# A change to a kernel

A Trainium2 kernel in raw Bass. Each change is traced through the code before it is run; then its result is given, and at the end why.

## The inputs

From the reference program:

~~~python
D_MODEL = 1024
BATCH = 1
SEQ = 512
DEPTH = 1
MLA_HEADS = 8
MLA_NOPE = 64
MLA_ROPE = 32
MLA_V = 64
MLA_Q_LORA = 512
MLA_KV_LORA = 256
DIL_HEADS = 8
DIL_HEAD_DIM = 64
DIL_PATTERNS = ((128, 1), (512, 4), (2048, 16))
DIL_WIDTH = DIL_HEADS * DIL_HEAD_DIM
MIX_WIDTH = MLA_HEADS * MLA_V + DIL_WIDTH
IN_COLS = MLA_Q_LORA + MLA_KV_LORA + MLA_ROPE + 3 * DIL_WIDTH
SPLITS = (MLA_Q_LORA,
          MLA_Q_LORA + MLA_KV_LORA,
          MLA_Q_LORA + MLA_KV_LORA + MLA_ROPE,
          MLA_Q_LORA + MLA_KV_LORA + MLA_ROPE + DIL_WIDTH,
          MLA_Q_LORA + MLA_KV_LORA + MLA_ROPE + 2 * DIL_WIDTH)
D_FF = 2816
CONV_WIDTH = 3
ROPE_THETA = 10000.0
EPS = 1e-6
Q_BLOCK = 128
NEG_INF = -1e30
DEPTH_2 = 2
MIX_WIDTH_2 = D_MODEL
DA_WIDTH = MIX_WIDTH_2 // 2
SC_WIDTH = MIX_WIDTH_2 // 4
LRU_WIDTH = MIX_WIDTH_2 - DA_WIDTH - SC_WIDTH
DA_HEAD_DIM = 64
DA_HEADS = DA_WIDTH // (2 * DA_HEAD_DIM)
NUM_BUCKETS = 32
MAX_DISTANCE = 128
SUBLN_EPS = 1e-5
SC_KERNEL = 3
def setup_inputs(seed=0):
    out = dict(first_inputs(seed))
    for name, value in second_inputs(seed + 1).items():
        if name != "x":
            out[name + "_2"] = value
    return out
def setup_inputs(seed=0):
    import zlib
    import numpy as np
    out = dict(_drawn_inputs(seed))
    spreads = {}
    factors = {'g_mix_norm': 5.883,
     'g_q_lat': 8.0,
     'g_kv_lat': 3.434,
     'g_mla_q_nope': 8.0,
     'g_mla_q_pe': 8.0,
     'g_mla_k_nope': 8.0,
     'g_mla_k_pe': 8.0,
     'g_dil_q': 8.0,
     'g_dil_k': 8.0,
     'b_conv': 4.054,
     'ffn1_norm_2': 4.244,
     'lam_k1_2': 5.199,
     'lam_k2_2': 8.0,
     'subln_gain_2': 20.081,
     'lru_conv_b_2': 113.392,
     'lru_ba_2': 200.0,
     'lru_bx_2': 200.0,
     'ffn2_norm_2': 6.284,
     'final_norm_2': 20.871,
     'lru_wa_2': 28.008,
     'lru_lambda_2': 25.312,
     'lru_conv_w_2': 8.0,
     'lru_wx_2': 8.0}
    for name, (base, spread) in spreads.items():
        noise = np.random.default_rng([zlib.crc32(name.encode()), seed]).standard_normal(out[name].shape)
        drawn = base * np.exp(spread * noise) if base else spread * noise
        out[name] = __import__('jax').numpy.asarray(drawn.astype(out[name].dtype))
    for name, factor in factors.items():
        out[name] = (out[name] * factor).astype(out[name].dtype)
    return out
~~~

## The kernel

This version passes the check below. Parts that the changes do not touch are left out, as marked.

~~~python
from contextlib import ExitStack
import math
import numpy as np
import concourse.bass as bass
from concourse import mybir
from concourse.alu_op_type import AluOpType as ALU
ACT = mybir.ActivationFunctionType
F32 = mybir.dt.float32
F32R = mybir.dt.float32r
I32 = mybir.dt.int32
P = 128
S = 512
D = 1024
DT = D // P
FF = 2816
FT = FF // P
HALF = FT // 2
UB = 16
LAYERS = 2
NEG = -1e30
TILE = S * 4
FFNS = ("c", "10", "20", "11", "21")
ADA_EARLY = 8
U_ADA = 24
HEADS = 16
Z_HOST = (6, 8, 10, 12, 18, 14, 16)
Z_UNITS = (6, 8, 10, 12, 14, 16)
IN2_ORDER = (0, 2, 4, 1, 3, 6, 7, 8, 5, 9, 10)
def ffn_units(f):
    names = []
    for i in range(HALF):
        names += [("gate" + f, i), ("up" + f, i)]
    return names + [("down" + f, 3 * c + part) for c in range(4) for part in range(3)]
def split_units():
    names = [("lat", n) for n in range(3)] + [("z", 18), ("qb", 0), ("qb", 1), ("kvb", 0)] + [("z", f) for f in Z_UNITS]
    names += [("wo", n) for n in range(4)]
    for f in FFNS:
        if f[0] == "2":
            names += [("in2" + f[1], n) for n in IN2_ORDER] + [("wout" + f[1], n) for n in range(4)]
        names += ffn_units(f)
    return names
UNITS = split_units()
UNIT = {name: n for n, name in enumerate(UNITS)}
N_QB, N_KVB, N_WO = UNIT["qb", 0], UNIT["kvb", 0], UNIT["wo", 0]
N_GATE, N_UP = UNIT["gatec", 0], UNIT["upc", 0]
ADA_AFTER = {("qb", 0): (8,), ("qb", 1): (9,), ("kvb", 0): (10,), ("z", 8): (11, 12),
             ("z", 10): (13, 14), ("z", 12): (15, 16), ("z", 14): (17, 18), ("z", 16): (19,)} | {("upc", 2 * n + 2): (20 + n,) for n in range(4)}
BY_DVE = tuple(range(ADA_EARLY, U_ADA))
EARLY = (4, 0, 5, 1, 6, 2, 7, 3)
def stream_order():
    out = []
    for name in UNITS:
        out.append(name)
        out += [("ada", a) for a in ADA_AFTER.get(name, ())]
    return out
STREAM = stream_order()
AT = {name: v for v, name in enumerate(STREAM)}
U_PAD = 0
def stored_order():
    out = [("ada", a) for a in range(ADA_EARLY, U_ADA)]
    out += [("lat", n) for n in range(3)] + [("qb", 0), ("qb", 1), ("kvb", 0)] + [("z", f) for f in Z_HOST]
    out += [("w_o", n) for n in range(4)]
    for f in FFNS:
        if f[0] == "2":
            out += [("in2" + f[1], n) for n in range(11)] + [("pad", f)] + [("w_out" + f[1], n) for n in range(4)]
        out += ffn_units(f)
    return out + [("pad", 0), ("pad", 1)]
STORED = {name: v for v, name in enumerate(stored_order())}
U_ALL = len(STORED)
def column_plan():
    at, n = {}, 0
    for name, w in (("c", 8), ("b_ada", 48), ("g_mix", 8), ("g_q_lat", 4), ("g_kv_lat", 2), ("g_q", 1),
                    ("g_k", 1), ("g_dq", 1), ("g_dk", 1), ("g_ffn", 8), ("w_conv0", 44), ("w_conv1", 44),
                    ("w_conv2", 44), ("b_conv", 44), ("final", 8), ("ffn1_0", 8), ("freq_dil", 1), ("freq_mla", 1)):
        at[name] = n
        n += w
    return at, n
def layer_plan():
    at, n = {}, 0
    for name, w in (("ffn1", 8), ("mix", 8), ("ffn2", 8), ("next", 8), ("subln", 1), ("sc_w", 6), ("lru_w", 8),
                    ("lru_b", 2), ("lambda", 2), ("ba", 2), ("bx", 2), ("lam", 4), ("lam_init", 1),
                    ("sub_scale", 1)):
        at[name] = n
        n += w
    return at, n
COL, NCOL = column_plan()
LCOL, NLCOL = layer_plan()
CONST = {name: n * P for n, name in enumerate(("ident", "ones", "perm64", "permq"))}
# ... lines 89 to 98 stand in the diff
C2 = float(np.round((TWO_PI - C1) * 2 ** 22) / 2 ** 22)
C3 = TWO_PI - C1 - C2
MAGIC = 1.5 * 2 ** 23
LOG_EXP = "natural_log_exp_and_others"
SUB_EPS = 1e-5
class Signals:
    def __init__(self, nc, ctx):
        self.nc, self.ctx = nc, ctx
        self.sems, self.count, self.value, self.built = {}, {}, {}, False
    def inc(self, kind, *step, by=1):
        if kind not in self.sems:
            self.sems[kind] = self.ctx.enter_context(self.nc.semaphore("s_" + kind))
        self.count[kind] = self.count.get(kind, 0) + by
        if self.built:
            assert self.value[step] == (kind, self.count[kind]), (kind, step)
        else:
            assert step not in self.value, step
            self.value[step] = (kind, self.count[kind])
        return self.sems[kind], by
    def land(self, kind, *step):
        return self.inc(kind, *step, by=16)
    def at(self, *step):
        if not self.built:
            return None, 0
        kind, v = self.value[step]
        return self.sems[kind], v
class Mute:
    def __getattr__(self, name):
        return self
    def __call__(self, *args, **kw):
        return self
def build(nc, wstream, ada_in, x_in, pos_in, cols_in, layer_in, const_in, strip_in, bucket_in, rel_in, lru_in, y_out):
    scratch = nc.dram_tensor("bias_by_distance", (8, 640), F32, kind="Internal").ap()
    strips_dram = nc.dram_tensor("bias_strips", (8, P, S), F32, kind="Internal").ap()
    with ExitStack() as ctx:
        sig = Signals(nc, ctx)
        inc, land, at = sig.inc, sig.land, sig.at
        top = [-(-nc.sbuf_base // 64) * 64]
        def place(name, shape, dt=F32, where=None):
            if where is None:
                where = top[0]
                top[0] += -(-int(np.prod(shape[1:])) * 4 // 32) * 32
                assert top[0] <= nc.sbuf_usable_end, name
            return nc.alloc_sbuf_tensor_at(name, shape, dt, offset=where)
        raw = [place(f"raw{s}", [P, UB, P]) for s in range(2)]
        whi = [place(f"whi{s}", [P, UB, P], F32R) for s in range(2)]
        wlo = [place(f"wlo{s}", [P, UB, P], F32R) for s in range(2)]
        x = place("x", [P, DT, S])
        ahi = place("ahi", [P, DT, S], F32R)
        alo = place("alo", [P, DT, S], F32R)
        big = top[0]
        hhi = place("hhi", [P, FT, S], F32R)
        hlo = place("hlo", [P, FT, S], F32R)
        def region(name, tile, shape, dt=F32):
            return place(name, shape, dt, big + int(tile * TILE))
        const = place("const", [P, len(CONST) * P])
        cols = place("cols", [P, NCOL])
        lc = [place(f"lc{l}", [P, NLCOL]) for l in range(LAYERS)]
        bd = [place(f"bd{l}", [P, 4, P]) for l in range(LAYERS)]
        mod = place("mod", [P, 48])
        gcol = place("gcol", [P, 16])
        small = place("small", [P, 16])
        own = place("own", [P, 8])
        sel = place("sel", [P, 250])
        gains = place("gains", [P, 4])
        lsmall = [place(f"lsmall{l}", [P, 32]) for l in range(LAYERS)]
        sq = [place(f"sq{s}", [P, S]) for s in range(2)]
        tmp = [place(f"tmp{s}", [P, S]) for s in range(4)]
        at_rstd = top[0]
        rstd = place("rstd", [P, S])
        stat = [place(f"stat{s}", [P, 16]) for s in range(4)]
        ps = ctx.enter_context(nc.psum_tensor("ps", [P, 8, S], F32))
        early = region("early", 0, [P, ADA_EARLY, UB, P])
        c32 = region("c32", 33.25, [P, DT, 32])
        part = [region(f"part{i}", 42 + 0.5 * i, [P, 2 * P]) for i in range(4)]
        lat_hi, lat_lo = region("lat_hi", 0, [P, 4, S], F32R), region("lat_lo", 4, [P, 4, S], F32R)
        zq, zk = region("zq", 0, [P, 4, S]), region("zk", 4, [P, 4, S])
        kpe = region("kpe", 8, [P, S])
        qn, qp, kn = region("qn", 17, [P, 4, S]), region("qp", 21, [P, 2, S]), region("kn", 4, [P, 4, S])
        qt, kt_ = region("qt", 9, [P, 8, S]), region("kt", 17, [P, 8, S])
# ... lines 179 to 233 left out
        def bank(b, m=P, n=S, lo=0):
# ... lines 235 to 280 left out
        def pe_program(pe):
# ... lines 282 to 419 left out
                    u, m = N_KVB, P
                    blocks = [(*kv_weights(kt, 1, P * t[1], m), kv_hi[:, kt, :], kv_lo[:, kt, :]) for kt in range(2)]
                if before(PROJECTED, t, 2):
                    pe.wait_ge(*at("tile", before(PROJECTED, t, 2)))
                pe.wait_ge(*at("lo", u))
                for n, (wh, wl, hi, lo) in enumerate(blocks):
                    pe.matmul(bank(b, m), wh, hi, start=(n == 0), stop=False)
                    pe.matmul(bank(b, m), wl, hi, start=False, stop=False)
                    ins = pe.matmul(bank(b, m), wh, lo, start=False, stop=(n == len(blocks) - 1))
                ins.then_inc(*(inc("unit", "unit", u) if t in UNIT_ENDS else inc("tile_mm", "tile_mm", t)))
            def statistics(t):
                n = NORMED.index(t)
                pe.wait_ge(*at("tile", t))
                if t == "pe":
                    ins = pe.matmul(bank(3), sel[0:96, SEL_PE:SEL_PE + P], sq[n % 2][0:96, :], start=False, stop=False)
                elif t[0] == "qn":
                    w = SEL_Z + 16 - 2 * t[1]
                    ins = pe.matmul(bank(3), sel[:, w:w + P], sq[n % 2][:], start=False, stop=False)
                elif t[0] == "qp":
                    w = SEL_P + 4 - 4 * t[1]
                    ins = pe.matmul(bank(3), sel[:, w:w + P], sq[n % 2][:], start=False, stop=(t[1] == 1))
                elif t[0] == "kn":
                    w = SEL_Z + 16 - 2 * t[1]
                    ins = pe.matmul(bank(2), sel[:, w:w + P], sq[n % 2][:], start=False, stop=(t[1] == 3))
                else:
                    w = SEL_Z + 16 - 2 * t[1]
                    pe.wait_ge(*at("sin", ("qp", 0)))
                    ins = pe.matmul(bank(7), sel[:, w:w + P], sq[n % 2][:], start=(t[1] == 0), stop=(t[1] == 7))
                ins.then_inc(*inc("stat", "stat", t))
            def turn(t):
                tile, rows, by, _, _ = source(t)
                n = TURNED.index(t)
                pe.wait_ge(*at("tile", t))
                if t == "pe":
                    pe.wait_ge(*at("turn_by"))
                    pe.wait_ge(*at("lat_lo", "q", 2))
                elif t[0] == "qp":
                    pe.wait_ge(*(at("sin", before(TURNED, t, 2)) if n >= 2 else at("lat_lo", "q", 3)))
                b = 6 + n % 2
                pe.matmul(bank(b, rows), turn_by[by][0:rows, 0:rows], tile, start=True, stop=True).then_inc(*inc("turned_t", "turned_t", t))
            def scale(t, b, *free):
                for step in free:
                    pe.wait_ge(*at(*step))
                if t == "rms":
                    pe.wait_ge(*at("r", "kv"))
                    ins = pe.matmul(bank(b), rows[:, 512:640], r_of["kv"][:], start=True, stop=True)
                elif t == "pe":
                    pe.wait_ge(*at("r", "q"))
                    ins = pe.matmul(bank(b, 96), rows_4[:, 192:288], r_of["q"][:], start=True, stop=True)
                elif t[0] == "qn":
                    ins = pe.matmul(bank(b), rows[:, P * t[1]:P * t[1] + P], r_of["q"][:], start=True, stop=True)
                elif t[0] == "qp":
                    ins = pe.matmul(bank(b), rows_4[:, P * t[1]:P * t[1] + P], r_of["q"][:], start=True, stop=True)
                elif t[0] == "kn":
                    pe.wait_ge(*at("r", "kv"))
                    ins = pe.matmul(bank(b), rows[:, P * t[1]:P * t[1] + P], r_of["kv"][:], start=True, stop=True)
                else:
                    pe.wait_ge(*at("r", "z"))
                    ins = pe.matmul(bank(b), rows[:, P * t[1]:P * t[1] + P], r_of["z"][:], start=True, stop=True)
                ins.then_inc(*inc("scale", "scale", t))
            def head_scores(h, *free):
                for step in free:
                    pe.wait_ge(*at(*step))
                pe.wait_ge(*at("head", ("kn", h // 2)))
                if h in (0, 2):
                    pe.wait_ge(*at("k_pe", h // 2))
                pe.wait_ge(*at("q_pe", h))
                if h > 0:
                    pe.wait_ge(*at("top", h - 1))
                for i in Q_ORDER:
                    b, off, _ = QAT[i]
                    ins = pe.matmul(ps[:, b, off:off + P * (i + 1)], qt[0:96, h, P * i:P * (i + 1)], kt_[0:96, h, 0:P * (i + 1)], start=True, stop=True)
                ins.then_inc(*inc("scores", "scores", h))
            def pair_scores(p, step):
                if step == 0:
                    pe.wait_ge(*at("head", ("z", p - 4)))
                    pe.wait_ge(*at("head", ("z", p)))
                    pe.wait_ge(*(at("pair_top", p - 1, 1) if p > 4 else at("top", 7)))
                else:
                    pe.wait_ge(*at("pair_top", p, 0))
                for e, i in MAP_STEP[step]:
                    b, off = MAP_AT[e, i]
                    lo, w = 64 * e, P * (i + 1)
                    ins = pe.matmul(ps[:, b, off:off + w], zq[lo:lo + 64, p - 4, P * i:w], zk[lo:lo + 64, p - 4, 0:w], start=True, stop=True)
                ins.then_inc(*inc("scores", "pair_scores", p, step))
            def head_values(h, *free):
                for step in free:
                    pe.wait_ge(*at(*step))
                pe.wait_ge(*(at("values_ok", h // 2) if h < 8 else at("tile", ("z", 8 + (h - 8) // 2))))
                if h:
                    pe.wait_ge(*at("turned", h - 1, 1))
                src = vt[:, h // 2, :] if h < 8 else zv[:, (h - 8) // 2, :]
                for j in range(4):
                    ins = pe.transpose(ps[:, 4, P * j:P * (j + 1)], src[:, P * j:P * (j + 1)], C("ident"))
                ins.then_inc(*inc("values", "values", h))
            def head_turn(h, banks):
                maps = E[h % 2] if h < 8 else E_pair[h // 2][h % 2]
                pe.wait_ge(*(at("exp", h) if h < 8 else at("norm", h)))
                for b in banks:
                    if b == 2:
                        pe.wait_ge(*at("turned", h, 0))
                    elif b == 1 and h % 2 == 0:
                        pe.wait_ge(*at("vtok", h))
                    else:
                        pe.wait_ge(*(at("turned", h - 1, 2 - b) if h else at("values_ok", 3)))
                    for j in range(4):
                        if KAT[j][0] == b:
                            for i in range(j, 4):
                                src, to = QAT[i][2] + P * j, KAT[j][1] + P * (i - j)
                                ins = pe.transpose(ps[:, (3, 4, 3)[b], to:to + P], maps[:, src:src + P], C("ident"))
                    ins.then_inc(*inc("turn", "turn", h, b))
            def head_mix(h, *free):
                e = h % 2
                for step in free:
                    pe.wait_ge(*at(*step))
                pe.wait_ge(*at("vtok", h - e))
                if e == 0 and h:
                    pe.wait_ge(*at("out_lo", h // 2 - 1))
                for i in range(4):
                    if i < 3:
                        pe.wait_ge(*at("turned", h, i))
                    lo = P * i + 64 * e
                    for j in range(i + 1):
                        src = KAT[j][2] + P * (i - j)
                        ins = pe.matmul(ps[:, 5, lo:lo + 64], PT[:, src:src + P], vtok[:, j, 64 * e:64 * e + 64], start=(j == 0), stop=(j == i))
                ins.then_inc(*inc("mix", "mix", h))
            def pair_mix(p):
                pe.wait_ge(*at("vtok", 2 * p))
                pe.wait_ge(*at("out_lo", p - 1))
                for j, b in ((0, 0), (1, 1), (3, 1), (2, 2)):
                    pe.wait_ge(*at("turned", 2 * p + 1, b))
                    src, w = KAT[j][2], S - P * j
                    for e in range(2):
                        ins = pe.matmul(ps[64 * e:64 * e + 64, 5, P * j:S], vtok[:, j, 64 * e:64 * e + 64], PT_pair[e][:, src:src + w], start=(j == 0), stop=(j == 2))
                ins.then_inc(*inc("mix", "pair_mix", p))
            def pair_features(p):
                pe.wait_ge(*at("otok", p))
                for i in range(4):
                    ins = pe.transpose(ps[:, 5, P * i:P * (i + 1)], otok1[:, P * i:P * (i + 1)], C("ident"))
                ins.then_inc(*inc("features", "pair_features", p))
            def z_half(j, half, b, *free):
                u, m = UNIT["z", 6 + j - j % 2 if j < 8 else 6 + j - j % 2], j % 2
                if half == 0:
                    pe.wait_ge(*at("lo", u))
                for step in free:
                    pe.wait_ge(*at(*step))
                for kt in range(4 * half, 4 * half + 4):
                    ins = mm3(bank(b), u % 2, kt * 2 + m, P, ahi[:, kt, :], alo[:, kt, :], kt == 0, kt == DT - 1)
                if half:
                    ins.then_inc(*(inc("unit", "unit", u) if m else inc("tile_mm", "z_mm", j)))
            product("pe")
            for j in range(2):
                lat_sum("kv", j)
            ada_before = ("lat_lo", "kv", 1)
            for n, t in enumerate(PROJECTED):
                if n + 1 < len(PROJECTED):
                    product(PROJECTED[n + 1])
                if t in TURNED:
                    turn(t)
                if t in NORMED:
                    statistics(t)
                if t in SUMS_AFTER:
                    pe.wait_ge(*at(*ada_before))
                    ada_sums(SUMS_AFTER[t], 1, 0)
                    ada_before = ("mod", SUMS_AFTER[t])
                if t == ("v", 0):
                    scale("pe", 0, ("rows",), ("lat_lo", "kv", 0))
# ... lines 587 to 696 left out
            for c in range(4, 8):
                wo_rest(c, range(4), {4: ("turned", HEADS - 1, 2), 5: ("turned", HEADS - 1, 1), 6: ("out_lo", 7), 7: ("head", ("z", 7))}[c])
            total_last("wo", "x_wo")
            pe.wait_ge(*at("x_wo", 0))
            w = mla_out[0][0][:]
            for _ in range(27):
                pe.matmul(bank(0), w[:, 0:P], w, start=True, stop=True)
            def feed_forward(f, a_key, before, root):
                for i in range(HALF):
                    g, v = UNIT["gate" + f, i], UNIT["up" + f, i]
                    for m in range(2):
                        pe.wait_ge(*(at("gate_out", f, i - 1, m) if i else at(*before[m])))
                    unit(g, (0, 1), (lambda kt: ("a", a_key, kt)) if i == 0 else None, a_parts)
                    if i == 0 and root:
                        pe.wait_ge(*at("added", a_key, DT - 1))
                        total(6, a_key)
                    for m in range(2):
                        pe.wait_ge(*(at("up_out", f, i - 1, m) if i else at(*before[2 + m])))
                    unit(v, (2, 3), None, a_parts)
                    if f == "c" and i in (2, 4, 6, 8):
                        ada_sums(19 + i // 2, 7, 0)
                for c in range(4):
                    banks = (2 * (c % 2), 2 * (c % 2) + 1)
                    for m in range(2):
                        if c >= 2:
                            pe.wait_ge(*at("x_" + f, 2 * (c - 2) + m))
                        else:
                            pe.wait_ge(*at("gate_out" if c == 0 else "up_out", f, HALF - 1, m))
                    for part in range(3):
                        u = UNIT["down" + f, 3 * c + part]
                        n = min(8, FT - 8 * part)
                        pe.wait_ge(*at("lo", u))
                        if u == len(UNITS) - 1:
                            for m in range(2):
                                for kt in range(n):
                                    t = 8 * part + kt
                                    ins = mm3(bank(banks[m]), u % 2, kt * 2 + m, P, hhi[:, t, :], hlo[:, t, :], False, t == FT - 1)
                                ins.then_inc(*(inc("unit", "unit", u) if m else inc("tile_mm", "end_mm")))
                            continue
                        for kt in range(n):
                            t = 8 * part + kt
                            if c == 0:
                                pe.wait_ge(*at("hidden", f, t))
                            for m in range(2):
                                ins = mm3(bank(banks[m]), u % 2, kt * 2 + m, P, hhi[:, t, :], hlo[:, t, :], t == 0, t == FT - 1)
                        ins.then_inc(*inc("unit", "unit", u))
            feed_forward("c", "conv", [("x_wo", 0), ("x_wo", 1), ("x_wo", 2), ("x_wo", 4)], False)
            def layer(l):
                before = "x_c" if l == 0 else "x_20"
                feed_forward(f"1{l}", f"1{l}", [(before, 4 + n) for n in range(4)], True)
                in2 = [UNIT[f"in2{l}", n] for n in IN2_ORDER]
                for c in range(2):
                    for m in range(2):
                        pe.wait_ge(*at(f"x_1{l}", 4 + 2 * c + m))
                    unit(in2[c], (2 * c, 2 * c + 1), (lambda kt: ("a", f"in2{l}", kt)) if c == 0 else None, a_parts)
                    if c == 0:
                        pe.wait_ge(*at("added", f"in2{l}", DT - 1))
                        total(6, f"in2{l}")
                def quarter(n):
                    c, m, half = 2 + n // 4, n // 2 % 2, n % 2
                    u = in2[c]
                    if n % 4 == 0:
                        pe.wait_ge(*at("lo", u))
                    if n == 0:
                        pe.wait_ge(*at("rstd", f"in2{l}"))
                    if n % 2 == 0 and n >= 4:
                        pe.wait_ge(*at("z2", l, 2 * IN2_ORDER[c - 1] + m))
                    for kt in range(4 * half, 4 * half + 4):
                        ins = mm3(bank(6 + m), u % 2, kt * 2 + m, P, ahi[:, kt, :], alo[:, kt, :], kt == 0, kt == DT - 1)
                    if n % 4 == 3:
                        ins.then_inc(*inc("unit", "unit", u))
                    elif half:
                        ins.then_inc(*inc("tile_mm", "z2_mm", l, 2 * IN2_ORDER[c] + m))
                def scores(h, step):
                    if step == 0:
                        pe.wait_ge(*at("z2", l, h))
                        pe.wait_ge(*at("z2", l, 4 + h))
                        pe.wait_ge(*(at("top2", l, h - 1, 1) if h else at("z2", l, 5)))
                    else:
                        pe.wait_ge(*at("top2", l, h, 0))
                    for m, i in MAP_STEP[step]:
                        b, off = MAP_AT[m, i]
                        lo, w = 64 * m, P * (i + 1)
                        ins = pe.matmul(ps[:, b, off:off + w], z2[lo:lo + 64, h, P * i:w], z2[lo:lo + 64, 4 + h, 0:w], start=True, stop=True)
                    ins.then_inc(*inc("scores", "scores2", l, h, step))
                def values(h, *free):
                    pe.wait_ge(*at("z2", l, 8 + h))
                    for step in free:
                        pe.wait_ge(*at(*step))
                    for j in range(4):
                        ins = pe.transpose(ps[:, 4, P * j:P * (j + 1)], z2[:, 8 + h, P * j:P * (j + 1)], C("ident"))
                    ins.then_inc(*inc("values", "values2", l, h))
                def turn(h, banks, *free):
                    for step in free:
                        pe.wait_ge(*at(*step))
                    for b in banks:
                        pe.wait_ge(*(at("turned2", l, h, 0) if b == 2 else at("prob2", l, h)))
                        for j in range(4):
                            if KAT[j][0] == b:
                                for i in range(j, 4):
                                    src, to = QAT[i][2] + P * j, KAT[j][1] + P * (i - j)
                                    ins = pe.transpose(ps[:, (3, 4, 3)[b], to:to + P], EE[h % 2][0][:, src:src + P], C("ident"))
                        ins.then_inc(*inc("turn", "turn2", l, h, b))
                def mix(h):
                    pe.wait_ge(*at("vtok2", l, h))
                    if h > 0:
                        pe.wait_ge(*at("mixed_lo", l, h - 1))
                    for i in range(4):
                        if i < 3:
                            pe.wait_ge(*at("turned2", l, h, i))
                        for j in range(i + 1):
                            src = KAT[j][2] + P * (i - j)
                            ins = pe.matmul(ps[:, 5, P * i:P * (i + 1)], PT2[:, src:src + P], vtok2[:, j, :], start=(j == 0), stop=(j == i))
                    ins.then_inc(*inc("mix", "mix2", l, h))
                def features(h):
                    pe.wait_ge(*at("otok", l, h))
                    for i in range(4):
                        ins = pe.transpose(ps[:, 5, P * i:P * (i + 1)], otok[:, P * i:P * (i + 1)], C("ident"))
                    ins.then_inc(*inc("features", "features", l, h))
                def lru_gates(f, *free):
                    pe.wait_ge(*at("lru_x", l, f))
                    pe.wait_ge(*at("bd", LAYERS - 1))
                    for step in free:
                        pe.wait_ge(*at(*step))
                    pe.matmul(bank(3), bd[l][:, f, :], W[0][:], start=True, stop=True).then_inc(*inc("gate_mm", "gate_mm", l, f, 0))
                    pe.matmul(bank(4), bd[l][:, 2 + f, :], W[0][:], start=True, stop=True).then_inc(*inc("gate_mm", "gate_mm", l, f, 1))
                def out_part(c):
                    u = UNIT[f"wout{l}", c // 4]
                    pe.wait_ge(*at("lo", u))
                    if c < 2:
                        pe.wait_ge(*at("z2", l, 20 + c))
                    elif c in (5, 6):
                        pe.wait_ge(*at("x_part2", l, c - 5))
                    for kt in range(4):
                        if c == 0:
                            pe.wait_ge(*at("mixed_lo", l, 4 + kt))
                        ins = mm3(bank(OUT_BANK[c]), u % 2, wo_block(c, kt), P, *mixed_parts(4 + kt), kt == 0, kt == 3)
                    ins.then_inc(*(inc("unit", "unit", u) if c % 4 == 3 else inc("tile_mm", "out_part", l, c)))
                def out_rest(c):
                    u = UNIT[f"wout{l}", 2 + c // 4]
                    pe.wait_ge(*at("lo", u))
                    if c >= 4:
                        pe.wait_ge(*at(f"x_wout{l}", c - 4))
                    elif c < 3:
                        pe.wait_ge(*at("x_part2", l, c + 2))
                    for kt in range(4):
                        if c == 0:
                            pe.wait_ge(*at("mixed_lo", l, kt))
                        ins = mm3(bank(c % 4), u % 2, wo_block(c, kt), P, *mixed_parts(kt), kt == 0, kt == 3)
                    if c % 2:
                        ins.then_inc(*(inc("unit", "unit", u) if c % 4 == 3 else inc("tile_mm", "out_rest", l, c)))
                quarter(0)
                scores(0, 0)
                quarter(1)
                quarter(2)
                scores(0, 1)
                quarter(3)
                quarter(4)
                values(0)
                quarter(5)
                quarter(6)
                turn(0, (0, 1), ("vtok2", l, 0))
                scores(1, 0)
                turn(0, (2,))
                quarter(7)
                quarter(8)
                mix(0)
# ... lines 864 to 923 left out
        def act_program(act):
# ... lines 925 to 989 left out
            def split_half(u, e):
                act.wait_ge(*at("raw", AT[UNITS[u]]))
                w = slice(8 * e, 8 * e + 8)
# ... lines 993 to 1092 left out
            def z_out(j, b):
                u = UNIT["z", 6 + j - j % 2]
                act.wait_ge(*(at("unit", u) if j % 2 else at("z_mm", j)))
                if j < 8:
# ... lines 1097 to 1102 left out
                    for r in range(4):
                        w, to = slice(32 * r, 32 * r + 32), 32 * (r ^ 1)
# ... lines 1105 to 1137 left out
            def head_exp(h):
                act.wait_ge(*at("top", h))
                st, e = stat[h % 2], E[h % 2]
                for i in Q_ORDER:
                    w = slice(QAT[i][2], QAT[i][2] + P * (i + 1))
# ... lines 1143 to 1160 left out
            def pair_exp(p, step):
                act.wait_ge(*at("pair_top", p, step))
                for e in range(2):
                    st, maps = stat_pair(p, e), E_pair[p][e]
                    for i in MAP_ROWS[step, e][0]:
                        w = slice(QAT[i][2], QAT[i][2] + P * (i + 1))
# ... lines 1167 to 1257 left out
            def layer(l):
# ... lines 1259 to 1264 left out
                def exp(h, step):
                    act.wait_ge(*at("top2", l, h, step))
                    for m in range(2):
                        st, e = stat[2 * (h % 2) + m], EE[h % 2][m]
                        for i in MAP_ROWS[step, m][0]:
                            w = slice(QAT[i][2], QAT[i][2] + P * (i + 1))
# ... lines 1271 to 1397 left out
        def dve_program(dve):
# ... lines 1399 to 1508 left out
            def split_half(u, e):
                dve.wait_ge(*at(*(("hi", u) if e else ("hi_half", u))))
                w = slice(8 * e, 8 * e + 8)
# ... lines 1512 to 1661 left out
            def head(t, b):
                dve.wait_ge(*at("scale", t))
                tile, rows, _, _, _ = source(t)
                if t[0] in ("qn", "kn"):
# ... lines 1666 to 1668 left out
                    for e in range(2):
                        w = slice(64 * e, 64 * e + 64)
# ... lines 1671 to 1730 left out
            def pair_top(p, step):
# ... lines 1732 to 1736 left out
                for e in range(2):
                    st, maps = stat_pair(p, e), E_pair[p][e]
                    for i in MAP_ROWS[step, e][0]:
                        b, off = MAP_AT[e, i]
# ... lines 1741 to 1744 left out
                for e in range(2):
                    st, at_ = stat_pair(p, e), MAP_ROWS[step, e][1]
# ... lines 1747 to 1749 left out
            def pair_norm(p):
                for e in range(2):
# ... lines 1752 to 1755 left out
                    for i in Q_ORDER:
                        w = slice(QAT[i][2], QAT[i][2] + P * (i + 1))
# ... lines 1758 to 1920 left out
            def layer(l):
# ... lines 1922 to 1930 left out
                def top(h, step):
# ... lines 1932 to 1935 left out
                    for m in range(2):
# ... lines 1937 to 1939 left out
                        for i in MAP_ROWS[step, m][0]:
                            b, off = MAP_AT[m, i]
# ... lines 1942 to 1945 left out
                    for m in range(2):
                        st, at_ = stat[2 * slot + m], MAP_ROWS[step, m][1]
# ... lines 1948 to 1950 left out
                def prob(h):
# ... lines 1952 to 1962 left out
                    for i in Q_ORDER:
                        w = slice(QAT[i][2], QAT[i][2] + P * (i + 1))
# ... lines 1965 to 2127 left out
        def pool_program(pool):
# ... lines 2129 to 2168 left out
            for r in range(4):
                w, at_ = slice(32 * r, 32 * r + 32), COL["g_dq"]
# ... lines 2171 to 2184 left out
            for n, w in enumerate((slice(0, 2), slice(2, 8))):
# ... lines 2186 to 2266 left out
        for program, engine in programs:
# ... lines 2268 to 2307 left out
    tiles = list(range(12)) + [18, 19] + list(range(12, 18)) + [20, 21]
# ... lines 2309 to 2416 left out
~~~

## The check

Each version is built for the chip and then run in the instruction-level simulator with its race detector on. The run must end, and the outputs must be finite and agree with the reference within bounds. A version can fail by a data race, a semaphore race, a deadlock, NaN or inf, wrong values, a read of memory that it has not written, or a refusal by the build. The simulator fills memory that was never written with NaN and refuses most reads of bytes that still belong to an earlier tile. The race detector takes semaphore waits and drains, with what follows from them, as order. Queue order serves between TensorE's matmuls and transposes, except in the row-tile case below; on another engine it does not order a compute instruction's write after an earlier compute instruction's read, whatever the distance. It also counts as data races, when nothing orders them, two engines on one PSUM bank and 32-partition quadrant, reads included; two matmuls from different row tiles of one tiling mode into one bank and quadrant; and two Pool instructions in which different Q7 cores both read or both write the same 16 partitions, the cores being counted from each operand's start partition. A wait on an engine's compute instruction covers its earlier compute instructions. Most reads of SBUF or PSUM bytes last written under another tensor's name are refused, padding included.

## Change 1, to the kernel above

~~~diff
--- before.py
+++ after.py
@@ -89,10 +89,10 @@
 QAT = {3: (0, 0, 0), 2: (1, 0, 512), 0: (1, 384, 896), 1: (2, 0, 1024)}
 KAT = {0: (0, 0, 0), 1: (1, 0, 512), 3: (1, 384, 896), 2: (2, 0, 1024)}
 Q_ORDER = (3, 2, 0, 1)
-MAP_AT = {(0, 3): (0, 0), (1, 3): (1, 0), (0, 1): (2, 0),
-          (0, 2): (0, 0), (1, 1): (2, 0), (1, 2): (1, 0), (0, 0): (0, 384), (1, 0): (1, 384)}
-MAP_STEP = (((0, 3), (1, 3), (0, 1)), ((0, 2), (1, 1), (1, 2), (0, 0), (1, 0)))
-MAP_ROWS = {(0, 0): ((3, 1), slice(1, 4, 2)), (0, 1): ((3,), slice(3, 4)), (1, 0): ((2, 0), slice(0, 3, 2)), (1, 1): ((1, 2, 0), slice(0, 3))}
+MAP_AT = {(0, 3): (0, 0), (1, 3): (1, 0),
+          (0, 1): (2, 0), (1, 2): (1, 0), (0, 2): (0, 0), (1, 0): (1, 384), (1, 1): (2, 256), (0, 0): (0, 384)}
+MAP_STEP = (((0, 3), (1, 3)), ((0, 1), (1, 2), (0, 2), (1, 0), (1, 1), (0, 0)))
+MAP_ROWS = {(0, 0): ((3,), slice(3, 4)), (0, 1): ((3,), slice(3, 4)), (1, 0): ((1, 2, 0), slice(0, 3)), (1, 1): ((2, 0, 1), slice(0, 3))}
 PACKED = 1280
 TWO_PI = 2 * math.pi
 C1 = 6.28125
~~~

### Trace

1. The single hunk.
- `MAP_AT`: (1,1) moves from bank 2 offset 0 to bank 2 offset 256; (0,1) stays at (2, 0); all other places stay. It touches PSUM bank 2 in `pair_scores`, `scores`, `pair_top`, `top`.
- `MAP_STEP`: (0,1) moves from step 0 to step 1; step 1 is reordered to (0,1), (1,2), (0,2), (1,0), (1,1), (0,0).
- `MAP_ROWS`: (0,0) becomes ((3,), slice(3,4)); (1,0) becomes ((1,2,0), slice(0,3)); (1,1) is reordered to (2,0,1). It touches `stat` columns and `E_pair`/`EE` ranges.
- No semaphore steps are added or removed.

2. The writing lines. `pair_scores` has `lo, w = 64 * e, P * (i + 1)` and `pe.matmul(ps[:, b, off:off + w], zq[lo:lo + 64, p - 4, P * i:w], zk[lo:lo + 64, p - 4, 0:w], start=True, stop=True)`. The operands start at partition 0 for e=0 and 64 for e=1, with 64 rows. The Trainium skill, "TensorE: Matmul & The Clock Gate", says the row of the tile position follows the operands' start partition. So e=0 and e=1 are different row tiles of one tiling mode. Each output `ps[:, b, ...]` covers 128 partitions, all four quadrants.

3. Bounds, new step 1, in issue order:
- (0,1): bank 2, columns 0:256, row tile 0.
- (1,2): bank 1, 0:384, row tile 64.
- (0,2): bank 0, 0:384, row tile 0.
- (1,0): bank 1, 384:512, row tile 64.
- (1,1): bank 2, 256:512, row tile 64.
- (0,0): bank 0, 384:512, row tile 0.

Step 0 writes (0,3) to bank 0, 0:512 and (1,3) to bank 1, 0:512. Every output ends at or below 512 and no two of a step share columns.

4. Do the `start=True` flags destroy values? (1,1) clears the written-bits of bank 2 after (0,1) has written there. The Trainium skill, "PSUM — Partial Sum Buffer", says the flag clears bits and leaves data. Each score is a single matmul with nothing accumulated on top, so (0,1) keeps its values.

5. Does any bank receive both row tiles within one step? Bank 0 gets only e=0 and bank 1 only e=1. Bank 2 gets (0,1) from row tile 0 and (1,1) from row tile 64.

In the old tables (0,1) was in step 0 and (1,1) in step 1. Between them stood `pe.wait_ge(*at("pair_top", p, 0))`. The DVE's `pair_top(p, 0)` reads the step 0 scores, so that wait separated the two row tiles.

Now both sit inside `for e, i in MAP_STEP[step]:`. That loop holds no `wait_ge` and no drain, and the only increment is `ins.then_inc(*inc("scores", "pair_scores", p, step))` after the loop. The three matmuls between them go to banks 1, 0 and 1 and are ordered only by the queue. The check does not accept queue order across row tiles, and counts two such matmuls into one bank and quadrant as a race. The PSUM page says likewise that different row tiles may not use one bank at once and that software must synchronise them. Disjoint columns 0:256 and 256:512 do not help, since the rule is per bank and quadrant. This pair is unordered.

6. Trips. The `p > 4` test and `zq[..., p - 4, ...]` with four tiles give p = 4 to 7. At p=4, step 1 waits for ("pair_top", 4, 0) and then issues both bank 2 matmuls. p=5 and p=7 do the same after their own waits. `scores(h, step)` in `layer` uses `lo = 64 * m` on `z2` with the same tables, so the pair repeats for every head of both layers. The first occurrence is `pair_scores(4, 1)`.

7. Readers. `MAP_ROWS[step, e]` for step 0 gives row 3 for both e, matching `MAP_STEP[0]`. Step 1 gives {1,2,0} for e=0 and {2,0,1} for e=1, matching the six matmuls. Slices 3:4 and 0:3 cover `stat` columns 0 to 3 once each. `pair_top` takes `b, off = MAP_AT[e, i]`, so it follows (1,1) to offset 256. The bodies of `pair_top`, `pair_exp`, `top` and `exp` are partly left out.

8. Reuse of bank 2 across pairs. Its first write is now in step 1, after ("pair_top", p, 0), which follows step 0, which waited for ("pair_top", p - 1, 1). The earlier DVE reads of bank 2 are therefore done. The write comes later than before; whether another user takes bank 2 in that span lies in the call order, which is left out.

9. Waits and space. The same steps are incremented once each, so semaphore values are unchanged and no cycle arises. No buffer grows, and operand shapes are those already used.

10. Weighing. Bounds, values and readers close. The bank 2 pair of step 5, (0,1) from row tile 0 and (1,1) from row tile 64 with no wait between, is unordered on every schedule. The forecast is a data race on PSUM bank 2, first met in `pair_scores(4, 1)`.

Verdict before the run: it fails with a data race (chance of passing: 6 in 100).

### Result

The version failed with a data race.

~~~text
PsumBankConflict: PSUM bank conflict (core 0): PE WRITE(ps) and the earlier PE WRITE(ps) both use PSUM bank 2, partitions 0-31, and nothing orders them: the earlier instruction is PE instruction #949 and engine PE is only synchronized with PE instructions through #927. PSUM collision: two Tensor Engine matmuls from different row tiles (stationary operands at SBUF partitions 0 and 64, tiling mode 64x128) write the same PSUM bank quadrant (partitions 0-127 and 0-127) without ordering. The PE array runs different row tiles of one tiling mode concurrently; on trn2 this is NRT error 1004 (PSUM_COLLISION) at 4 or more fp32 columns per matmul and silently wrong sums at 1-2 columns.
Prior Instruction I-4368 :  PE Matmult wait:S[s_top]>=9 out=[dt.float32@ps_set+1024:[[4096, 128], [1, 256]]] in=[dt.float32@zk_94_set:[[2048, 64], [1, 256]], dt.float32@zq_93_set+128:[[2048, 64], [1, 128]]] start_tensor_calc=True stop_tensor_calc=True tile_size=(64, 128) tile_position=(0, 0) 
Current Instruction I-4372 :  PE Matmult out=[dt.float32@ps_set+1280:[[4096, 128], [1, 256]]] in=[dt.float32@zk_94_set+131072:[[2048, 64], [1, 256]], dt.float32@zq_93_set+131200:[[2048, 64], [1, 128]]] start_tensor_calc=True stop_tensor_calc=True tile_size=(64, 128) tile_position=(64, 0) 
~~~

## Trying a fix

Step 5 of the trace found this fault. I-4368, at `ps_set+1024`, is (0,1); I-4372, at `ps_set+1280`, is (1,1), in bank 2 from row tiles 0 and 64. A repair must put a semaphore wait between them, in `scores` too.

~~~diff
--- before.py
+++ after.py
@@ -501,5 +501,9 @@
                     b, off = MAP_AT[e, i]
                     lo, w = 64 * e, P * (i + 1)
+                    if (e, i) == (1, 1):
+                        pe.wait_ge(*at("pair_low", p))
                     ins = pe.matmul(ps[:, b, off:off + w], zq[lo:lo + 64, p - 4, P * i:w], zk[lo:lo + 64, p - 4, 0:w], start=True, stop=True)
+                    if (e, i) == (0, 1):
+                        ins.then_inc(*inc("scores", "pair_low", p))
                 ins.then_inc(*inc("scores", "pair_scores", p, step))
             def head_values(h, *free):
@@ -778,5 +782,9 @@
                         b, off = MAP_AT[m, i]
                         lo, w = 64 * m, P * (i + 1)
+                        if (m, i) == (1, 1):
+                            pe.wait_ge(*at("low2", l, h))
                         ins = pe.matmul(ps[:, b, off:off + w], z2[lo:lo + 64, h, P * i:w], z2[lo:lo + 64, 4 + h, 0:w], start=True, stop=True)
+                        if (m, i) == (0, 1):
+                            ins.then_inc(*inc("scores", "low2", l, h))
                     ins.then_inc(*inc("scores", "scores2", l, h, step))
                 def values(h, *free):
~~~

The (1,1) matmul now waits for the completion of (0,1), issued earlier in the same queue, so bank 2 is ordered and no cycle arises. `Signals` recounts later `scores` values. The extra increment follows `pair_top(p, 0)` or `top2`, hence the step 0 readers' waits, and the closing increment follows the new wait. The remaining risk is a left-out reader or user of bank 2 that relied on row 1 being in step 0; that seems small. Chance of passing: 88 in 100.

The patched version passed the check.

The patch cures the fault: (1,1) is issued only once (0,1) has completed, which gives up any overlap of those two matmuls and keeps the new tables. The run passed with both hunks together, so the `scores` hunk is not proven alone; the patched version was not run on a chip. The text before the patch says that a repair "must put a semaphore wait between them". That is too narrow: the check also takes a drain as order, and putting the two matmuls in different banks, or in different steps as the old tables did, would part them too.

## Why change 1 failed

Different row tiles may not write one PSUM bank and quadrant at once, and software must order them: so say the message and the Trainium skill, "PSUM — Partial Sum Buffer". Before the change `pe.wait_ge(*at("pair_top", p, 0))` stood between the two writers of bank 2.

On a chip, an overlap of these 256-column writes raises error 1004; whether they overlap with three matmuls between them was not run.

The trace in hindsight. Step 5 decided it, and step 6 named `pair_scores(4, 1)`, which the message's offsets confirm. Step 5's claim about what the old "pair_top" wait followed, step 7's readers and step 8's reuse of bank 2 rested on left-out bodies and call order. The patched version keeps the new tables and adds only increments and their waits, so the doubts of steps 7 and 8, and step 4's written-bits, close in the simulator. Step 5's claim about the old wait is borne out by the kernel above, which passed.

To carry over. When a table change moves matmuls between steps or banks, list for each bank the operands' start partitions, and check that writes from different row tiles of one tiling mode into one bank and quadrant have between them a drain or a semaphore wait that covers the earlier write, disjoint columns or not.
